# Deeper buffering for the gated-attention query, key and cross-term tiles

A Trainium2 kernel in Tile, reviewed for correctness before it was run.

## The reference

~~~python
import math
import jax
import jax.numpy as jnp
from jax import lax
import numpy as np
D_MODEL = 1024
BATCH = 1
SEQ = 1024
DEPTH = 1
DEC_BATCH = 1
DEC_SEQ = 256
PAST_LEN = 128
F32 = jnp.float32
N_MIXERS = 4
EXPAND = 2
E_WIDTH = EXPAND * D_MODEL
NORM_EPS = 1e-6
CHUNK = 64
HG_DK = 128
HG_HEADS = E_WIDTH // HG_DK
HG_DV = E_WIDTH // HG_HEADS
HY_EMB = 33
HY_BANDS = (HY_EMB - 1) // 2
HY_FH = 64
HY_INNER = 2
HY_SHORT = 3
HY_FAST_DECAY = 0.3
HY_SLOW_DECAY = 1.5
HY_TARGET = 1e-2
HY_FILTER_SCALE = 0.05
RT_HEADS = 4
RT_QK = D_MODEL
RT_DK = RT_QK // RT_HEADS
RT_DV = E_WIDTH // RT_HEADS
RT_ROPE_BASE = 10000.0
LRU_CONV = 4
LRU_BLOCKS = 16
LRU_BS = E_WIDTH // LRU_BLOCKS
LRU_C = 8.0
N_HG = len(range(0, DEPTH, N_MIXERS))
N_HY = len(range(1, DEPTH, N_MIXERS))
N_RT = len(range(2, DEPTH, N_MIXERS))
N_LRU = len(range(3, DEPTH, N_MIXERS))
kernel_name = 'hybrid_bidir_interleaved_encoder'
def _rms(x):
    return x * lax.rsqrt(jnp.mean(x * x, axis=-1, keepdims=True) + NORM_EPS)
def _flip(t):
    return jnp.flip(t, axis=1)
def _depthwise_conv(x, w, b, left):
    K, C = w.shape
    y = lax.conv_general_dilated(x, w.astype(x.dtype)[:, None, :], window_strides=(1,),
                                 padding=[(left, K - 1 - left)],
                                 dimension_numbers=('NWC', 'WIO', 'NWC'), feature_group_count=C)
    return y + b
def _to_chunks(t):
    B, L, H, d = t.shape
    return t.reshape(B, L // CHUNK, CHUNK, H, d).transpose(1, 0, 3, 2, 4)
def _from_chunks(t):
    n, B, H, C, d = t.shape
    return t.transpose(1, 0, 3, 2, 4).reshape(B, n * C, H, d)
def _gated_chunkwise(q, k, v, g):
    B, L, H, dk = q.shape
    dv = v.shape[-1]
    lower = jnp.tril(jnp.ones((CHUNK, CHUNK), dtype=bool))
    mid = CHUNK // 2
    def step(S, blk):
        qb, kb, vb, gb = blk
        b = jnp.cumsum(gb, axis=2)
        b_ref = b[:, :, mid:mid + 1]
        b_last = b[:, :, CHUNK - 1:]
        scores = jnp.einsum('bhtd,bhsd->bhts', qb * jnp.exp(b - b_ref), kb * jnp.exp(b_ref - b))
        scores = jnp.where(lower, scores, 0.0)
        o = (jnp.einsum('bhts,bhsv->bhtv', scores, vb)
             + jnp.einsum('bhtd,bhdv->bhtv', qb * jnp.exp(b), S))
        S = (jnp.exp(b_last)[:, :, 0, :, None] * S
             + jnp.einsum('bhsd,bhsv->bhdv', kb * jnp.exp(b_last - b), vb))
        return S, o
    S0 = jnp.zeros((B, H, dk, dv), F32)
    _, o = lax.scan(step, S0, (_to_chunks(q), _to_chunks(k), _to_chunks(v), _to_chunks(g)))
    return _from_chunks(o)
def _retention_chunkwise(q, k, v, log_gamma):
    B, L, H, dk = q.shape
    dv = v.shape[-1]
    pos = jnp.arange(CHUNK, dtype=F32)
    rel = pos[:, None] - pos[None, :]
    decay = jnp.where(rel >= 0, jnp.exp(log_gamma[:, None, None] * jnp.maximum(rel, 0.0)), 0.0)
    q_dec = jnp.exp(log_gamma[:, None] * (pos + 1.0))[None, :, :, None]
    k_dec = jnp.exp(log_gamma[:, None] * (CHUNK - 1.0 - pos))[None, :, :, None]
    c_dec = jnp.exp(log_gamma * CHUNK)[None, :, None, None]
    def step(R, blk):
        qb, kb, vb = blk
        scores = jnp.einsum('bhtd,bhsd->bhts', qb, kb) * decay
        o = (jnp.einsum('bhts,bhsv->bhtv', scores, vb)
             + q_dec * jnp.einsum('bhtd,bhdv->bhtv', qb, R))
        R = c_dec * R + jnp.einsum('bhsd,bhsv->bhdv', kb * k_dec, vb)
        return R, o
    R0 = jnp.zeros((B, H, dk, dv), F32)
    _, o = lax.scan(step, R0, (_to_chunks(q), _to_chunks(k), _to_chunks(v)))
    return _from_chunks(o)
def _rotary(t):
    B, L, H, d = t.shape
    inv = RT_ROPE_BASE ** (-jnp.arange(0, d, 2, dtype=F32) / d)
    ang = jnp.arange(L, dtype=F32)[:, None] * inv[None]
    cos = jnp.cos(ang)[None, :, None]
    sin = jnp.sin(ang)[None, :, None]
    t1, t2 = t[..., :d // 2], t[..., d // 2:]
    return jnp.concatenate([t1 * cos - t2 * sin, t1 * sin + t2 * cos], axis=-1)
def _hgrn2_mixer(h, lb, w_in, norm_g, w_out):
    B, L, _ = h.shape
    q, f_fw, f_bw, i, z = jnp.split(h @ w_in, 5, axis=-1)
    def heads(t):
        return t.reshape(B, L, HG_HEADS, -1)
    q = heads(jax.nn.silu(q))
    i = heads(i)
    def gate(f_raw):
        f = lb + (1.0 - lb) * jax.nn.sigmoid(f_raw)
        return heads(1.0 - f), heads(jnp.log(f))
    k_fw, g_fw = gate(f_fw)
    k_bw, g_bw = gate(f_bw)
    o = (_gated_chunkwise(q, k_fw, i, g_fw)
         + _flip(_gated_chunkwise(_flip(q), _flip(k_bw), _flip(i), _flip(g_bw))))
    o = (_rms(o) * norm_g).reshape(B, L, E_WIDTH)
    return (o * jax.nn.silu(z)) @ w_out
def _hyena_filters(L, w1, b1, w2, b2, w_out, freq):
    t = jnp.linspace(0.0, 1.0, L, dtype=F32)[:, None]
    w = 2.0 * math.pi * jnp.arange(L, dtype=F32)[:, None] / L
    bands = jnp.linspace(1e-4, HY_BANDS - 1, HY_BANDS, dtype=F32)[None]
    z = jnp.concatenate([t, jnp.cos(bands * w), -jnp.sin(bands * w)], axis=-1)
    a = jnp.sin(freq * (z @ w1 + b1))
    for j in range(HY_INNER):
        a = jnp.sin(freq * (a @ w2[j] + b2[j]))
    filt = a @ w_out
    max_decay = math.log(HY_TARGET) / HY_FAST_DECAY
    min_decay = math.log(HY_TARGET) / HY_SLOW_DECAY
    deltas = jnp.abs(jnp.linspace(min_decay, max_decay, E_WIDTH, dtype=F32))
    window = jnp.exp(-t * deltas)
    return filt[:, :E_WIDTH] * window, filt[:, E_WIDTH:] * window
def _bidir_fftconv(u, h_fw, h_bw):
    B, L, C = u.shape
    taps = jnp.concatenate([h_fw[:1] + h_bw[:1], h_fw[1:], jnp.zeros((1, C), F32), h_bw[:0:-1]], axis=0)
    u_f = jnp.fft.rfft(u, n=2 * L, axis=1)
    t_f = jnp.fft.rfft(taps, axis=0)
    return jnp.fft.irfft(u_f * t_f[None], n=2 * L, axis=1)[:, :L]
def _hyena_mixer(h, w_in, b_in, conv_w, conv_b, f_w1, f_b1, f_w2, f_b2, f_wout, f_freq, skip, w_out):
    B, L, _ = h.shape
    proj = h @ w_in + b_in
    vxx = _depthwise_conv(proj[..., :3 * E_WIDTH], conv_w, conv_b, left=HY_SHORT // 2)
    z = proj[..., 3 * E_WIDTH:]
    x0, x1, v = jnp.split(vxx, 3, axis=-1)
    h_fw, h_bw = _hyena_filters(L, f_w1, f_b1, f_w2, f_b2, f_wout, f_freq)
    u = x0 * v
    y = x1 * (_bidir_fftconv(u, h_fw, h_bw) + u * skip)
    return (y * jax.nn.silu(z)) @ w_out
def _retention_mixer(h, w_in, gn_g, w_out):
    B, L, _ = h.shape
    q, k, v, g = jnp.split(h @ w_in, [RT_QK, 2 * RT_QK, 2 * RT_QK + E_WIDTH], axis=-1)
    q = _rotary(q.reshape(B, L, RT_HEADS, RT_DK))
    k = _rotary(k.reshape(B, L, RT_HEADS, RT_DK)) * (RT_DK ** -0.5)
    v = v.reshape(B, L, RT_HEADS, RT_DV)
    head_idx = jnp.arange(RT_HEADS, dtype=F32)
    lg_fw = jnp.log1p(-jnp.exp2(-5.0 - head_idx))
    lg_bw = jnp.log1p(-jnp.exp2(-5.5 - head_idx))
    o = (_retention_chunkwise(q, k, v, lg_fw)
         + _flip(_retention_chunkwise(_flip(q), _flip(k), _flip(v), lg_bw)))
    o = _rms(o).reshape(B, L, E_WIDTH) * gn_g
    return (o * jax.nn.silu(g)) @ w_out
def _rglru_mixer(h, w_in, conv_w, conv_b, gate_w, gate_b, lam, w_out):
    B, L, _ = h.shape
    xb, z = jnp.split(h @ w_in, 2, axis=-1)
    xb = _depthwise_conv(xb, conv_w, conv_b, left=LRU_CONV // 2)
    xblk = xb.reshape(B, L, LRU_BLOCKS, LRU_BS)
    def combine(e1, e2):
        a1, b1 = e1
        a2, b2 = e2
        return a1 * a2, a2 * b1 + b2
    def direction(d, reverse):
        gates = (jnp.einsum('blnk,gnkj->gblnj', xblk, gate_w[d]).reshape(2, B, L, E_WIDTH)
                 + gate_b[d][:, None, None, :])
        r = jax.nn.sigmoid(gates[0])
        i = jax.nn.sigmoid(gates[1])
        log_a = -LRU_C * r * jax.nn.softplus(-lam[d].astype(F32))
        a = jnp.exp(log_a)
        b = jnp.sqrt(-jnp.expm1(2.0 * log_a)) * (i * xb)
        _, hs = lax.associative_scan(combine, (a, b), axis=1, reverse=reverse)
        return hs
    y = direction(0, False) + direction(1, True)
    return (y * jax.nn.silu(z)) @ w_out
def _trunk(x, c, ada_w, ada_b, norm_g, final_g, hg, hy, rt, lru):
    x = x.astype(F32)
    cs = jax.nn.silu(c.astype(F32))
    for layer in range(DEPTH):
        kind, j = layer % N_MIXERS, layer // N_MIXERS
        shift, scale, gate = jnp.split(cs @ ada_w[layer] + ada_b[layer], 3, axis=-1)
        h = _rms(x) * norm_g[layer] * (1.0 + scale[:, None]) + shift[:, None]
        if kind == 0:
            hg_lb, hg_w_in, hg_norm_g, hg_w_out = hg
            lb = jnp.cumsum(jax.nn.softmax(hg_lb.astype(F32), axis=0), axis=0)[layer]
            y = _hgrn2_mixer(h, lb, hg_w_in[j], hg_norm_g[j], hg_w_out[j])
        elif kind == 1:
            (hy_w_in, hy_b_in, hy_conv_w, hy_conv_b, hy_f_w1, hy_f_b1, hy_f_w2, hy_f_b2,
             hy_f_wout, hy_f_freq, hy_skip, hy_w_out) = hy
            y = _hyena_mixer(h, hy_w_in[j], hy_b_in[j], hy_conv_w[j], hy_conv_b[j], hy_f_w1[j],
                             hy_f_b1[j], hy_f_w2[j], hy_f_b2[j], hy_f_wout[j], hy_f_freq[j],
                             hy_skip[j], hy_w_out[j])
        elif kind == 2:
            rt_w_in, rt_gn_g, rt_w_out = rt
            y = _retention_mixer(h, rt_w_in[j], rt_gn_g[j], rt_w_out[j])
        else:
            lru_w_in, lru_conv_w, lru_conv_b, lru_gate_w, lru_gate_b, lru_lambda, lru_w_out = lru
            y = _rglru_mixer(h, lru_w_in[j], lru_conv_w[j], lru_conv_b[j], lru_gate_w[j],
                             lru_gate_b[j], lru_lambda[j], lru_w_out[j])
        x = x + gate[:, None] * y
    return _rms(x) * final_g
def setup_inputs(seed: int = 0) -> dict:
    key = jax.random.key(seed)
    ks = jax.random.split(key, 34)
    D, E = D_MODEL, E_WIDTH
    def nrm(k, shape, s):
        return s * jax.random.normal(k, shape, F32)
    a8 = jax.random.uniform(ks[32], (N_LRU, 2, E), F32, 0.9, 0.999)
    a = a8 ** (1.0 / LRU_C)
    return {
        'x_prompt': nrm(ks[0], (BATCH, SEQ, D), 1.0),
        'x_sample': nrm(ks[1], (DEC_BATCH, DEC_SEQ, D), 1.0),
        'c_prompt': nrm(ks[2], (BATCH, D), 1.0),
        'c_sample': nrm(ks[3], (DEC_BATCH, D), 1.0),
        'ada_w': nrm(ks[4], (DEPTH, D, 3 * D), 0.5 * D ** -0.5),
        'ada_b': nrm(ks[5], (DEPTH, 3 * D), 0.02),
        'norm_g': 1.0 + nrm(ks[6], (DEPTH, D), 0.02),
        'final_g': 1.0 + nrm(ks[7], (D,), 0.02),
        'hg_lb': nrm(ks[8], (DEPTH + 1, E), 0.1),
        'hg_w_in': nrm(ks[9], (N_HG, D, 5 * E), D ** -0.5),
        'hg_norm_g': 1.0 + nrm(ks[10], (N_HG, HG_DV), 0.02),
        'hg_w_out': nrm(ks[11], (N_HG, E, D), E ** -0.5),
        'hy_w_in': nrm(ks[12], (N_HY, D, 4 * E), D ** -0.5),
        'hy_b_in': nrm(ks[13], (N_HY, 4 * E), 0.02),
        'hy_conv_w': nrm(ks[14], (N_HY, HY_SHORT, 3 * E), HY_SHORT ** -0.5),
        'hy_conv_b': nrm(ks[15], (N_HY, 3 * E), 0.02),
        'hy_f_w1': nrm(ks[16], (N_HY, HY_EMB, HY_FH), HY_EMB ** -0.5),
        'hy_f_b1': nrm(ks[17], (N_HY, HY_FH), 0.1),
        'hy_f_w2': nrm(ks[18], (N_HY, HY_INNER, HY_FH, HY_FH), HY_FH ** -0.5),
        'hy_f_b2': nrm(ks[19], (N_HY, HY_INNER, HY_FH), 0.1),
        'hy_f_wout': nrm(ks[20], (N_HY, HY_FH, 2 * E), HY_FILTER_SCALE * HY_FH ** -0.5),
        'hy_f_freq': 1.0 + nrm(ks[21], (N_HY, HY_FH), 0.02),
        'hy_skip': nrm(ks[22], (N_HY, E), 0.5),
        'hy_w_out': nrm(ks[23], (N_HY, E, D), E ** -0.5),
        'rt_w_in': nrm(ks[24], (N_RT, D, 2 * RT_QK + 2 * E), D ** -0.5),
        'rt_gn_g': 1.0 + nrm(ks[25], (N_RT, E), 0.02),
        'rt_w_out': nrm(ks[26], (N_RT, E, D), E ** -0.5),
        'lru_w_in': nrm(ks[27], (N_LRU, D, 2 * E), D ** -0.5),
        'lru_conv_w': nrm(ks[28], (N_LRU, LRU_CONV, E), LRU_CONV ** -0.5),
        'lru_conv_b': nrm(ks[29], (N_LRU, E), 0.02),
        'lru_gate_w': nrm(ks[30], (N_LRU, 2, 2, LRU_BLOCKS, LRU_BS, LRU_BS), LRU_BS ** -0.5),
        'lru_gate_b': nrm(ks[31], (N_LRU, 2, 2, E), 0.02),
        'lru_lambda': jnp.log(a) - jnp.log1p(-a),
        'lru_w_out': nrm(ks[33], (N_LRU, E, D), E ** -0.5),
    }
def reference(x_prompt, x_sample, c_prompt, c_sample, ada_w, ada_b, norm_g, final_g,
              hg_lb, hg_w_in, hg_norm_g, hg_w_out,
              hy_w_in, hy_b_in, hy_conv_w, hy_conv_b, hy_f_w1, hy_f_b1, hy_f_w2, hy_f_b2,
              hy_f_wout, hy_f_freq, hy_skip, hy_w_out,
              rt_w_in, rt_gn_g, rt_w_out,
              lru_w_in, lru_conv_w, lru_conv_b, lru_gate_w, lru_gate_b, lru_lambda, lru_w_out):
    hg = (hg_lb, hg_w_in, hg_norm_g, hg_w_out)
    hy = (hy_w_in, hy_b_in, hy_conv_w, hy_conv_b, hy_f_w1, hy_f_b1, hy_f_w2, hy_f_b2,
          hy_f_wout, hy_f_freq, hy_skip, hy_w_out)
    rt = (rt_w_in, rt_gn_g, rt_w_out)
    lru = (lru_w_in, lru_conv_w, lru_conv_b, lru_gate_w, lru_gate_b, lru_lambda, lru_w_out)
    y_prompt = _trunk(x_prompt, c_prompt, ada_w, ada_b, norm_g, final_g, hg, hy, rt, lru).astype(x_prompt.dtype)
    y_sample = _trunk(x_sample, c_sample, ada_w, ada_b, norm_g, final_g, hg, hy, rt, lru).astype(x_sample.dtype)
    return (y_prompt, y_sample)
_drawn_inputs = setup_inputs
def setup_inputs(seed=0):
    import zlib
    import numpy as np
    out = dict(_drawn_inputs(seed))
    spreads = {}
    factors = {'ada_b': 3.372, 'norm_g': 8.0, 'final_g': 2.863, 'hg_lb': 8.0, 'hg_norm_g': 8.0}
    for name, (base, spread) in spreads.items():
        noise = np.random.default_rng([zlib.crc32(name.encode()), seed]).standard_normal(out[name].shape)
        drawn = base * np.exp(spread * noise) if base else spread * noise
        out[name] = jnp.asarray(drawn.astype(out[name].dtype))
    for name, factor in factors.items():
        out[name] = (out[name] * factor).astype(out[name].dtype)
    return out
~~~

## The kernel before

This version deadlocked:

~~~text
DeadlockException: Deadlock detected!
Tile aa1_1_2335 (needed by I-2336, InstMemset from kernel.py::496) is waiting for a slot of tag 'aa_512' of pool 'pp' (bufs=2); all of that tag's slots are held by aa0_0_1586, aa0_1_1497.
Tile aa1_2_2531 (needed by I-2532, InstMemset from kernel.py::496) is waiting for a slot of tag 'aa_256' of pool 'pp' (bufs=1); all of that tag's slots are held by aa0_2_1704.
Tile awg2_1604 (needed by I-1605, InstDMACopy from kernel.py::287) is waiting for a slot of tag 'raw' of pool 'wp' (bufs=2); all of that tag's slots are held by awg0_1510, awg1_1521.
Tile qe0_1_1_1262 (needed by I-1266, InstTensorTensor from kernel.py::409) is waiting for a slot of tag 'qe_512' of pool 'pp' (bufs=2); all of that tag's slots are held by qe0_0_0_817, qe0_0_1_840.
Tile qe0_1_2_1308 (needed by I-1312, InstTensorTensor from kernel.py::409) is waiting for a slot of tag 'qe_256' of pool 'pp' (bufs=1); all of that tag's slots are held by qe0_0_2_863.
Tile xx0_1_1_1265 (needed by I-1276, InstTensorTensor from kernel.py::421) is waiting for a slot of tag 'xx_512' of pool 'pp' (bufs=2); all of that tag's slots are held by xx0_0_0_820, xx0_0_1_843.
Tile xx0_1_2_1311 (needed by I-1322, InstTensorTensor from kernel.py::421) is waiting for a slot of tag 'xx_256' of pool 'pp' (bufs=1); all of that tag's slots are held by xx0_0_2_866.
If the tiles on a line above must be live at the same time, raise bufs= for their tag or give some of them another tag.
[cut]
~~~

~~~python
import itertools
from contextlib import ExitStack
import concourse.bass as bass
import concourse.tile as tile
from concourse import bass_utils, mybir
from concourse.masks import make_identity
from concourse._compat import with_exitstack
F32 = mybir.dt.float32
F32R = mybir.dt.float32r
U8 = mybir.dt.uint8
U32 = mybir.dt.uint32
AF = mybir.ActivationFunctionType
ALU = mybir.AluOpType
PE = mybir.EngineType.PE
PSUM = bass.MemoryType.PSUM
DRAM = bass.MemoryType.DRAM
P = 128
D = 1024
KT = D // P
E = 2048
NH = 16
TP = 1024
TS = 256
T = TP + TS
NT = T // P
C = 64
EPS = 1e-6
SEGS = ((0, 512), (512, 512), (1024, 256))
HP = 400
LAG = (2.4,2.4)
PACE = (1.5, 1.5)
LAG_LAST = 4.0
PACE_LAST = 1.1
PACE_TAIL = 1.15
LEAD = 4
FIRST = (0, 8)
LAST = (7, 9)
@with_exitstack
def kernel_body(
    ctx: ExitStack,
    tc: tile.TileContext,
    x_prompt: bass.AP,
    x_sample: bass.AP,
    c_prompt: bass.AP,
    c_sample: bass.AP,
    ada_w: bass.AP,
    ada_b: bass.AP,
    norm_g: bass.AP,
    final_g: bass.AP,
    hg_lb: bass.AP,
    hg_w_in: bass.AP,
    hg_norm_g: bass.AP,
    hg_w_out: bass.AP,
    y_prompt: bass.AP,
    y_sample: bass.AP,
):
    nc = tc.nc
    pe, act, dve, pool, sp = nc.tensor, nc.scalar, nc.vector, nc.gpsimd, nc.sync
    w_in = hg_w_in[0].rearrange("(k p) n -> p k n", p=P)
    xs = [x_prompt[0, j * P:(j + 1) * P, :] for j in range(TP // P)] + \
         [x_sample[0, j * P:(j + 1) * P, :] for j in range(TS // P)]
    ys = [y_prompt[0, j * P:(j + 1) * P, :] for j in range(TP // P)] + \
         [y_sample[0, j * P:(j + 1) * P, :] for j in range(TS // P)]
    const = ctx.enter_context(tc.tile_pool(name="const", bufs=1))
    dram = ctx.enter_context(tc.tile_pool(name="dram", bufs=1, space=DRAM))
    ps = ctx.enter_context(tc.tile_pool(name="ps", bufs=1, space=PSUM))
    u_dram = dram.tile([P, NH - 1, T], F32, name="u_dram")
    u_last = dram.tile([P, 1, T], F32, name="u_last")
    gate_dram = dram.tile([2, D], F32, name="gate_dram")
    def pj_bank(name):
        return ps.tile([P, 512], F32, tag="pj", bufs=3, name=name)
    def tu_bank(name):
        return ps.tile([P, 512], F32, tag="tu", bufs=2, name=name)
    ident = const.tile([P, P], F32, name="ident")
    make_identity(nc, ident)
    eps_t = const.tile([P, 1], F32, name="eps_t")
    pool.memset(eps_t, EPS)
    ones_r = const.tile([P, P], F32R, name="ones_r")
    dve.memset(ones_r.bitcast(F32), 1.0 / P)
    lbT = const.tile([P, 2 * NH + 1], F32, name="lbT")
    f_scale = const.tile([P, NH], F32, name="f_scale")
    f_bias = const.tile([P, NH], F32, name="f_bias")
    k_bias = const.tile([P, NH], F32, name="k_bias")
    k_scale = const.tile([P, NH], F32, name="k_scale")
    ng_half = const.tile([P, 1], F32, name="ng_half")
    mod = const.tile([P, 2, KT, 2], F32, name="mod")
    csT = const.tile([P, KT, 2], F32, name="csT")
    wp = tc.alloc_tile_pool(name="wp", bufs=1, side="right")
    hpool = tc.alloc_tile_pool(name="hpool", bufs=1, side="right")
    h_hi = [hpool.tile([P, KT, sl], F32R, name=f"h_hi{i}") for i, (_, sl) in enumerate(SEGS)]
    h_lo = [hpool.tile([P, KT, sl], F32R, name=f"h_lo{i}") for i, (_, sl) in enumerate(SEGS)]
    def load_raw(src, name):
        raw = wp.tile([P, 1024], F32, tag="raw", bufs=2, name=f"{name}_r")
        a, b = src.shape[1], src.shape[2]
        sp.dma_start(raw.rearrange("p (a b) -> p a b", a=a), src)
        return raw, name, a
    def split_w(raw, name, a):
        hi = wp.tile([P, 1024], F32R, tag="whi", bufs=3, name=f"{name}_h")
        lo = wp.tile([P, 1024], F32R, tag="wlo", bufs=3, name=f"{name}_l")
        act.copy(hi, raw)
        pool.tensor_tensor(lo, raw, hi.bitcast(F32), ALU.subtract)
        return (hi.rearrange("p (a b) -> p a b", a=a), lo.rearrange("p (a b) -> p a b", a=a))
    order = []
    for e in range(NH):
        if e % 2 == 0:
            order += [("q", e), ("ff", e), ("v", e), ("fb", e), ("z", e)]
        else:
            order += [("ff", e), ("q", e), ("fb", e), ("z", e)]
    col = {"q": 0, "ff": E, "fb": 2 * E, "z": 4 * E}
    ready = {}
    def fetch_raw(i):
        kind, e = order[i]
        if kind == "v":
            return [load_raw(w_in[:, 4 * j:4 * j + 4, 3 * E + e * P:3 * E + (e + 2) * P], f"wv{e}_{j}")
                    for j in range(2)]
        c = col[kind] + e * P
        return load_raw(w_in[:, :, c:c + P], f"w{kind}{e}")
    def split(i, raw):
        ready[i] = [split_w(*r) for r in raw] if order[i][0] == "v" else split_w(*raw)
    def fetch(i):
        if i < len(order):
            split(i, fetch_raw(i))
    p0 = tc.alloc_tile_pool(name="p0", bufs=1)
    ada3 = ada_w[0].rearrange("(k p) n -> p k n", p=P)
    xT = [p0.tile([P, KT, sl], F32, name=f"xT{i}") for i, (_, sl) in enumerate(SEGS)]
    xts, p_acc, aws, raws, mrows = {}, {}, {}, {}, {}
    def load_x(j):
        xts[j] = p0.tile([P, D], F32, tag="xj", bufs=4, name=f"xj{j}")
        sp.dma_start(xts[j], xs[j])
    def load_mod(r, pieces=range(4)):
        for k0, i in [(0, 0), (0, 1), (4, 0), (4, 1)][pieces[0]:pieces[-1] + 1]:
            aws[r, k0, i] = p0.tile([P, 4, 256], F32, tag="aw", bufs=7, name=f"aw{r}_{k0}_{i}")
            sp.dma_start(aws[r, k0, i], ada3[:, k0:k0 + 4, i * D + r * 256:i * D + (r + 1) * 256])
    def norm_x(j):
        xj = xts[j]
        sq = p0.tile([P, D], F32, tag="sq", bufs=1, name=f"sq{j}")
        ssum = p0.tile([P, 1], F32, tag="ssum", bufs=4, name=f"ssum{j}")
        rst = p0.tile([P, 1], F32, tag="rst", bufs=4, name=f"rst{j}")
        act.activation(sq, xj, AF.Square, accum_out=ssum)
        act.activation(rst, ssum, AF.Sqrt, bias=eps_t, scale=1.0 / D)
        dve.reciprocal(rst, rst)
        dve.tensor_scalar_mul(xj, xj, rst)
    def transpose_x(j):
        xj = xts[j]
        si = min(j // 4, 2)
        c = slice(j * P - SEGS[si][0], (j + 1) * P - SEGS[si][0])
        for h in range(2):
            xp = ps.tile([P, 512], F32, tag=("tu", "sc")[h], bufs=2, name=f"xp{j}_{h}")
            for i in range(4):
                k = 4 * h + i
                pe.transpose(xp[:, i * P:(i + 1) * P], xj[:, k * P:(k + 1) * P], ident)
            (act.copy if h else dve.tensor_copy)(
                xT[si][:, 4 * h:4 * h + 4, c], xp.rearrange("p (i c) -> p i c", i=4))
    def make_h(si, r):
        grp = 0 if SEGS[si][0] < TP else 1
        hv = [xT[si][:, k, :] for k in (2 * r, 2 * r + 1)]
        hi = [h_hi[si][:, k, :] for k in (2 * r, 2 * r + 1)]
        lo = [h_lo[si][:, k, :] for k in (2 * r, 2 * r + 1)]
        shift, scale = [[mod[:, s, k, grp:grp + 1] for k in (2 * r, 2 * r + 1)] for s in range(2)]
        act.activation(hv[0], hv[0], AF.Identity, bias=shift[0], scale=scale[0])
        dve.tensor_scalar(hv[1], hv[1], scale[1], shift[1], ALU.mult, ALU.add)
        dve.tensor_copy(hi[0], hv[0])
        act.copy(hi[1], hv[1])
        pool.tensor_tensor(lo[0], hv[0], hi[0].bitcast(F32), ALU.subtract)
        dve.tensor_tensor(lo[1], hv[1], hi[1].bitcast(F32), ALU.subtract)
    def mod_mm(r):
        acc = mod_ps[:, (r % 2) * 256:(r % 2) * 256 + P]
        for k in range(KT):
            for j in range(4):
                pe.matmul(acc[32 * j:32 * j + 2], csT[:, k, :],
                          aws[r, k // 4 * 4, j // 2][:, k % 4, (j % 2) * P:(j % 2 + 1) * P],
                          start=k == 0, stop=k == KT - 1)
        mrows[r] = p0.tile([P, P], F32, tag="mrow", bufs=2, name=f"mrow{r}")
        dve.tensor_copy(mrows[r], acc)
    def mod_tr(r):
        tr = mod_ps[:, (r % 2) * 256 + P:(r % 2 + 1) * 256]
        pe.transpose(tr, mrows[r], ident)
        i2 = slice(2 * r, 2 * r + 2)
        dst = mod[:, :, i2, :]
        dve.tensor_tensor(dst, tr.rearrange("p (s i r) -> p s i r", s=2, r=32)[:, :, :, 0:2],
                          abT[:, :2, i2].broadcast_to([P, 2, 2, 2]), ALU.add)
        dve.scalar_tensor_tensor(dst[:, 1], dst[:, 1], 1.0, abT[:, 2, i2].broadcast_to([P, 2, 2]),
                                 ALU.add, ALU.mult)
    def first_project(r, accs):
        for i, si in accs:
            hi, lo = ready[i]
            for k in (2 * r, 2 * r + 1):
                for n, (a, h) in enumerate(((hi, h_hi), (hi, h_lo), (lo, h_hi))):
                    pe.matmul(p_acc[i, si], a[:, k, :], h[si][:, k, :],
                              start=k == n == 0, stop=k == KT - 1 and n == 2)
    with tc.manual_schedule():
        crow = p0.tile([2 * KT, P], F32, name="crow")
        sp.dma_start(crow[:KT], c_prompt.rearrange("o (k p) -> (o k) p", p=P))
        sp.dma_start(crow[KT:], c_sample.rearrange("o (k p) -> (o k) p", p=P))
        lbrow = p0.tile([2 * NH + 1, P], F32, name="lbrow")
        sp.dma_start(lbrow[:2 * NH], hg_lb.rearrange("l (h p) -> (l h) p", p=P))
        sp.dma_start(lbrow[2 * NH:], hg_norm_g)
        abn = p0.tile([24, P], F32, name="abn")
        sp.dma_start(abn[:16], ada_b[0, :2 * D].rearrange("(a p) -> a p", p=P))
        sp.dma_start(abn[16:], norm_g.rearrange("o (a p) -> (o a) p", p=P))
        for j in range(4):
            load_x(j)
        raws[0] = fetch_raw(0)
        lb_ps = tu_bank("lb_ps")
        pe.transpose(lb_ps[:, 96:112], crow, ident[:16, :16])
        act.activation(csT, lb_ps[:, 96:112].rearrange("p (c k) -> p k c", c=2), AF.Silu)
        pe.transpose(lb_ps[:, :2 * NH + 1], lbrow, ident[:2 * NH + 1, :2 * NH + 1])
        pe.transpose(lb_ps[:, 64:88], abn, ident[:24, :24])
        dve.tensor_copy(lbT, lb_ps[:, :2 * NH + 1])
        abT = p0.tile([P, 3, KT, 1], F32, name="abT")
        dve.tensor_copy(abT, lb_ps[:, 64:88].rearrange("p (s i o) -> p s i o", s=3, o=1))
        mod_ps = ps.tile([P, 512], F32, tag="ob", bufs=1, name="mod_ps")
        dve.memset(mod_ps, 0.0)
        def row(j):
            if j + 2 < 8:
                norm_x(j + 2)
            transpose_x(j)
            if j + 4 < NT:
                load_x(j + 4)
        norm_x(0)
        norm_x(1)
        for j in range(8):
            row(j)
            if j == 2:
                split(0, raws[0])
            if j == 3:
                load_mod(0)
                raws[1] = fetch_raw(1)
            if j == 5:
                load_mod(1, (0, 1, 2))
            if j == 6:
                split(1, raws[1])
        mod_mm(0)
        load_mod(1, (3,))
        mod_tr(0)
        make_h(0, 0)
        make_h(1, 0)
        for i in range(2):
            p_acc[i, 0] = pj_bank(f"pf{i}_0")
        norm_x(8)
        norm_x(9)
        first_project(0, ((0, 0), (1, 0)))
        row(8)
        row(9)
        for i in range(2):
            p_acc[i, 1] = ps.tile([P, 512], F32, tag="sc", bufs=2, name=f"pf{i}_1")
        make_h(2, 0)
        for i in range(2):
            p_acc[i, 2] = tu_bank(f"pf{i}_2")[:, :256]
        for r in range(1, 4):
            mod_mm(r)
            if r < 3:
                load_mod(r + 1)
            first_project(r - 1, ((0, 1),))
            mod_tr(r)
            if r == 3:
                raws[2] = fetch_raw(2)
                wv = [split_w(*raws[2][0])]
            for si in range(3):
                make_h(si, r)
            first_project(r - 1, ((1, 1), (0, 2), (1, 2)))
            if r < 3:
                first_project(r, ((0, 0), (1, 0)))
        first_project(3, ((0, 0), (0, 1), (0, 2), (1, 0)))
        ready[2] = wv + [split_w(*raws[2][1])]
        first_project(3, ((1, 1), (1, 2)))
        e0 = p0.tile([P, NH], F32, name="e0")
        e1 = p0.tile([P, NH], F32, name="e1")
        mx = p0.tile([P, NH], F32, name="mx")
        dve.tensor_tensor(mx, lbT[:, :NH], lbT[:, NH:2 * NH], ALU.max)
        dve.tensor_tensor(e0, lbT[:, :NH], mx, ALU.subtract)
        dve.tensor_tensor(e1, lbT[:, NH:2 * NH], mx, ALU.subtract)
        act.activation(e0, e0, AF.Exp)
        act.activation(e1, e1, AF.Exp)
        dve.tensor_tensor(e1, e1, e0, ALU.add)
        dve.reciprocal(e1, e1)
        dve.tensor_tensor(e0, e0, e1, ALU.mult)
        dve.tensor_scalar(f_scale, e0, -0.5, 0.5, ALU.mult, ALU.add)
        dve.tensor_tensor(f_bias, e0, f_scale, ALU.add)
        dve.tensor_scalar_mul(k_bias, f_scale, 0.5)
        dve.tensor_scalar_mul(k_scale, f_scale, -0.5)
        dve.tensor_scalar_mul(ng_half, lbT[:, 2 * NH:2 * NH + 1], 0.5)
    def gate_rows():
        aws, acc = {}, []
        def load(k):
            aws[k] = wp.tile([P, 1024], F32, tag="raw", bufs=2, name=f"awg{k}")
            sp.dma_start(aws[k], ada_w[0, k * P:(k + 1) * P, 2 * D:])
        def step(k):
            if k == 0:
                acc.append(pj_bank("gacc"))
            for j in range(4):
                pe.matmul(acc[0][32 * j:32 * j + 2, :256], csT[:, k, :], aws[k][:, j * 256:(j + 1) * 256],
                          start=k == 0, stop=k == KT - 1)
            if k < KT - 1:
                load(k + 1)
                return
            grow = pp.tile([P, 512], F32, tag="kt", bufs=2, name="grow")
            gb_ = grow[:, 256:]
            dve.memset(gb_, 0.0)
            for j in range(4):
                for c in range(2):
                    sp.dma_start(gb_[32 * j + c:32 * j + c + 1],
                                 ada_b[:, 2 * D + j * 256:2 * D + (j + 1) * 256])
            for j in range(4):
                r = slice(32 * j, 32 * j + 2)
                dve.tensor_tensor(grow[r, :256], gb_[r], acc[0][r, :256], ALU.add)
                sp.dma_start(gate_dram[:, j * 256:(j + 1) * 256], grow[32 * j:32 * j + 2, :256])
        load(0)
        return [lambda k=k: step(k) for k in range(KT)]
    p0.release()
    pp = tc.alloc_tile_pool(name="pp", bufs=1, reuse_waits="tile")
    reset = pp.tile([P, 512], U8, name="reset")
    pool.memset(reset, 1)
    pool.memset(reset.rearrange("p (n c) -> p n c", c=C)[:, :, 0:1], 0)
    m_fw = pp.tile([P, P], F32, name="m_fw")
    m_bw = pp.tile([P, P], F32, name="m_bw")
    pool.memset(m_fw, 1.0)
    pool.memset(m_bw, 1.0)
    pool.affine_select(m_fw, m_fw, pattern=[[1, P]], compare_op=ALU.is_ge, fill=0.0,
                       base=0, channel_multiplier=-1)
    pool.affine_select(m_bw, m_bw, pattern=[[-1, P]], compare_op=ALU.is_ge, fill=0.0,
                       base=0, channel_multiplier=1)
    a_bw = pp.tile([P, 4, P], F32, name="a_bw")
    pool.memset(a_bw, 0.0)
    def t4(tag, bufs, name, si, dt=F32):
        w = SEGS[si][1]
        return pp.tile([P, w], dt, tag=f"{tag}_{w}", bufs=bufs[0] if w == 512 else bufs[1], name=name)
    def chunks(t):
        return t.rearrange("p (n c) -> p n c", c=C)
    def halves(t):
        return t.rearrange("p (n a c) -> p n a c", a=2, c=C)
    v_t, g_t, k_t, q_t, z_t = {}, {}, {}, {}, {}
    f_t, dec_t, a_t, s_t = {}, {}, {}, {}
    def evac_gate(d):
        def f(e, si, acc):
            g = t4("g", (6, 3), f"g{e}_{d}_{si}", si)
            ins = act.activation(g, acc, AF.Tanh, scale=0.5)
            k = t4("k", (3, 2), f"k{e}_{d}_{si}", si)
            pool.tensor_scalar(k, g, k_scale[:, e:e + 1], k_bias[:, e:e + 1], ALU.mult, ALU.add)
            g_t[e, d, si], k_t[e, d, si] = g, k
            return ins
        return f
    def evac_silu(tag, dst):
        def f(e, si, acc):
            t = t4(tag, (3, 1) if tag == "q" else (3, 1), f"{tag}{e}_{si}", si)
            ins = act.activation(t, acc, AF.Tanh, scale=0.5)
            dve.scalar_tensor_tensor(t, t, 1.0, acc, ALU.add, ALU.mult)
            dst[e, si] = t
            return ins
        return f
    evac = {"q": evac_silu("q", q_t), "z": evac_silu("z", z_t), "ff": evac_gate(0), "fb": evac_gate(1)}
    seg_order = {"q": (0, 1, 2), "z": (1, 0, 2), "ff": (0, 1, 2), "fb": (1, 0, 2)}
    def project(kind, e, w, segs):
        hi, lo = w
        for si in segs:
            s0, sl = SEGS[si]
            acc = pj_bank(f"p{kind}{e}_{si}")
            n = 0
            for k in range(KT):
                for a, h in ((hi, h_hi), (hi, h_lo), (lo, h_hi)):
                    pe.matmul(acc[:, :sl], a[:, k, :], h[si][:, k, :],
                              start=n == 0, stop=n == 3 * KT - 1)
                    n += 1
                if k == KT - 1:
                    with tc.high_priority(offset=HP):
                        last = evac[kind](e, si, acc[:, :sl])
                yield 0.65 * sl / 512
            if kind == "q" and (e, 0, si) in f_t:
                queries(e, 0, si)
        if kind in ("ff", "fb") and (len(segs) == 3 or segs == (2,)):
            with tc.issue_after(last.ins):
                gates(e, 0 if kind == "ff" else 1)
    def project_v(e, w):
        for t in range(NT):
            acc = pj_bank(f"pv{e}_{t}")
            si = min(t // 4, 2)
            c = slice(t * P - SEGS[si][0], (t + 1) * P - SEGS[si][0])
            n = 0
            for k in range(KT):
                hi, lo = w[k // 4]
                for h, a in ((h_hi, hi), (h_hi, lo), (h_lo, hi)):
                    pe.matmul(acc[:, :2 * P], h[si][:, k, c], a[:, k % 4, :],
                              start=n == 0, stop=n == 3 * KT - 1)
                    n += 1
                if k == KT - 1:
                    with tc.high_priority(offset=HP):
                        v = pp.tile([P, 2 * P], F32, tag="v", bufs=10, name=f"vt{e}_{t}")
                        dve.tensor_copy(v, acc[:, :2 * P])
                        v_t[e, t] = v[:, :P]
                        v_t[e + 1, t] = v[:, P:]
                yield 0.33
    def gates(e, d):
        for si in seg_order["ff" if d == 0 else "fb"]:
            g = g_t[e, d, si]
            act.activation(g, g, AF.Ln, bias=f_bias[:, e:e + 1], scale=f_scale[:, e:e + 1])
        mid, last = (32, 63) if d == 0 else (31, 0)
        ca, cb = (0, 1) if d == 0 else (1, 0)
        for si in seg_order["ff" if d == 0 else "fb"]:
            s0, sl = SEGS[si]
            nb, nch = sl // P, sl // C
            g, k = g_t[e, d, si], k_t.pop((e, d, si))
            gs = g if d == 0 else g[:, ::-1]
            dve.tensor_tensor_scan(gs, reset[:, :sl], gs, 0.0, ALU.mult, ALU.add)
            qe = t4("qe", (2, 1), f"qe{e}_{d}_{si}", si)
            ke = t4("ke", (2, 1), f"ke{e}_{d}_{si}", si)
            ku = t4("ku", (2, 1), f"ku{e}_{d}_{si}", si)
            xx = t4("xx", (2, 1), f"xx{e}_{d}_{si}", si)
            g3 = chunks(g)
            dve.tensor_tensor(chunks(qe), g3, g3[:, :, mid:mid + 1].broadcast_to([P, nch, C]), ALU.subtract)
            dve.tensor_tensor(chunks(ku), g3[:, :, last:last + 1].broadcast_to([P, nch, C]), g3, ALU.subtract)
            act.activation(ke, qe, AF.Exp, scale=-1.0)
            act.activation(qe, qe, AF.Exp)
            act.activation(ku, ku, AF.Exp)
            act.activation(g, g, AF.Exp)
            g4, k4, u4, x4 = (halves(t) for t in (g, k, ku, xx))
            dec = pp.tile([P, nb, 2, 1], F32, tag="dec", bufs=4, name=f"dec{e}_{d}_{si}")
            dve.tensor_copy(dec, g4[:, :, :, last:last + 1])
            ds_ = pp.tile([P, nb], F32, tag="decs", bufs=8, name=f"decs{e}_{d}_{si}")
            dve.tensor_tensor(ds_, dec[:, :, 0, 0], dec[:, :, 1, 0], ALU.mult)
            dec_t[e, d, si] = ds_
            dve.tensor_tensor(x4[:, :, ca], u4[:, :, ca], k4[:, :, ca], ALU.mult)
            pool.tensor_tensor(u4[:, :, ca], x4[:, :, ca], dec[:, :, cb].broadcast_to([P, nb, C]), ALU.mult)
            dve.tensor_tensor(u4[:, :, cb], u4[:, :, cb], k4[:, :, cb], ALU.mult)
            (pool if e == NH - 1 and d == 1 else dve).tensor_tensor(ke, ke, k, ALU.mult)
            f_t[e, d, si] = (qe, ke, ku, x4, dec)
            if (e, si) in q_t:
                queries(e, d, si)
    def queries(e, d, si):
        nb = SEGS[si][1] // P
        ca, cb = (0, 1) if d == 0 else (1, 0)
        qe, _, _, x4, dec = f_t[e, d, si]
        q, g4 = q_t[e, si], halves(g_t[e, d, si])
        q4 = halves(q)
        dve.tensor_tensor(x4[:, :, cb], g4[:, :, cb], q4[:, :, cb], ALU.mult)
        pool.tensor_tensor(g4[:, :, cb], x4[:, :, cb], dec[:, :, ca].broadcast_to([P, nb, C]), ALU.mult)
        dve.tensor_tensor(g4[:, :, ca], g4[:, :, ca], q4[:, :, ca], ALU.mult)
        dve.tensor_tensor(qe, qe, q, ALU.mult)
    def attention(e):
        kts, sc_bank = {}, {}
        def used(d, si):
            b0 = SEGS[si][0] // P
            return [(b, b - b0) for b in range(b0, b0 + SEGS[si][1] // P) if b not in (LAST, FIRST)[d]]
        def keys(d, si):
            ku = f_t[e, d, si][2]
            bl = used(d, si)
            tp = tu_bank(f"kt{e}_{d}_{si}")
            for b, i in bl:
                c = slice(i * P, (i + 1) * P)
                pe.transpose(tp[:, c], ku[:, c], ident)
            kt = pp.tile([P, 512], F32, tag="kt", bufs=2, name=f"kts{e}_{d}_{si}")
            c = slice(bl[0][1] * P, (bl[-1][1] + 1) * P)
            dve.tensor_copy(kt[:, c], tp[:, c])
            kts[d, si] = kt
        def states(d, si):
            kt = kts[d, si]
            bl = used(d, si)
            up = tu_bank(f"up{e}_{d}_{si}")
            for b, i in bl if d == 0 else bl[::-1]:
                c = slice(i * P, (i + 1) * P)
                pe.matmul(up[:, c], kt[:, c], v_t[e, b], start=True, stop=True)
            for b, i in bl if d == 0 else bl[::-1]:
                c = slice(i * P, (i + 1) * P)
                s = pp.tile([P, P], F32, tag=f"s{d}", bufs=8, name=f"s{e}_{d}_{b}")
                if b in (FIRST, LAST)[d]:
                    dve.tensor_copy(s, up[:, c])
                else:
                    dve.scalar_tensor_tensor(s, s_t[d, b], dec_t[e, d, si][:, i:i + 1], up[:, c],
                                             ALU.mult, ALU.add)
                s_t[d, b + (1, -1)[d]] = s
        def scores(si):
            nb = SEGS[si][1] // P
            sps = [next(sc_ring), next(sc_ring)]
            f = [f_t[e, d, si] for d in (0, 1)]
            def diag(d, i, c):
                qe, ke = f[d][0], f[d][1]
                o = i * P + c * C
                pe.matmul(sps[d][c * C:(c + 1) * C, i, c * C:(c + 1) * C],
                          ke[:, o:o + C], qe[:, o:o + C], start=True, stop=True)
            def cross(d, i):
                x4 = f[d][3]
                ca, cb = (0, 1) if d == 0 else (1, 0)
                pe.matmul(sps[d][ca * C:(ca + 1) * C, i, cb * C:(cb + 1) * C],
                          x4[:, i, ca], x4[:, i, cb], start=True, stop=True)
            for i in range(nb):
                diag(0, i, 0)
                diag(0, i, 1)
                diag(1, i, 0)
                diag(1, i, 1)
                cross(0, i)
                cross(1, i)
            sc_bank[0] = sps[1]
            mshape = [P, nb, P]
            dve.memset(sps[0][32:64, :nb, 0:32], 0.0)
            dve.memset(sps[0][96:128, :nb, 64:96], 0.0)
            a_t[si] = t4("aa", (2, 1), f"aa{e}_{si}", si)
            pool.memset(a_t[si], 0.0)
            dve.copy_predicated(a_t[si].rearrange("p (n c) -> p n c", c=P),
                                m_fw.bitcast(U32).unsqueeze(1).broadcast_to(mshape), sps[0][:, :nb])
            dve.memset(sps[1][0:32, :nb, 32:64], 0.0)
            dve.memset(sps[1][64:96, :nb, 96:128], 0.0)
            dve.copy_predicated(a_bw[:, :nb], m_bw.bitcast(U32).unsqueeze(1).broadcast_to(mshape),
                                sps[1][:, :nb])
            pool.tensor_tensor(a_t[si].rearrange("p (n c) -> p n c", c=P),
                               a_t[si].rearrange("p (n c) -> p n c", c=P), a_bw[:, :nb], ALU.add)
        obs, mss, left = {}, {}, {}
        def outs(*bs):
            for b in bs:
                out(b)
        def out(b):
            si = min(b // 4, 2)
            s0, sl = SEGS[si]
            i = b - s0 // P
            if si not in obs:
                if si == 2:
                    obs[si] = sc_bank[0][:, 2:].rearrange("p n c -> p (n c)")
                else:
                    obs[si] = ps.tile([P, 512], F32, tag="ob", bufs=1, name=f"ob{e}_{si}")
                left[si] = sl // P
            ob = obs[si]
            c = slice(i * P, (i + 1) * P)
            ops = [(v_t[e, b], a_t[si][:, c])]
            if b not in FIRST:
                ops.append((s_t[0, b], g_t[e, 0, si][:, c]))
            if b not in LAST:
                ops.append((s_t[1, b], g_t[e, 1, si][:, c]))
            for n, (l, r) in enumerate(ops):
                pe.matmul(ob[:, c], l, r, start=n == 0, stop=n == len(ops) - 1)
            left[si] -= 1
            if left[si] == 0:
                tail = e == NH - 1 and si == 2
                rs = pp.tile([P, 512], F32, tag="kt" if tail else "rs", bufs=2 if tail else 1,
                             name=f"rs{e}_{si}")[:, :sl]
                sh = pp.tile([P, 512], F32R, tag="sh", bufs=1, name=f"sh{e}_{si}")[:, :sl]
                sl_ = pp.tile([P, 512], F32R, tag="sl", bufs=1, name=f"sl{e}_{si}")[:, :sl]
                u = z_t.pop((e, si))
                act.activation(rs, ob[:, :sl], AF.Square)
                dve.tensor_copy(sh, rs)
                dve.tensor_tensor(sl_, rs, sh.bitcast(F32), ALU.subtract)
                dve.scalar_tensor_tensor(u, ob[:, :sl], ng_half, u, ALU.mult, ALU.mult)
                mss[si] = (sh, sl_, u, rs)
        def norm(si):
            s0, sl = SEGS[si]
            sh, slo, u, rs = mss[si]
            ms = tu_bank(f"ms{e}_{si}")
            pe.matmul(ms[:, :sl], ones_r, sh, start=True, stop=False)
            pe.matmul(ms[:, :sl], ones_r, slo, start=False, stop=True)
            act.activation(rs, ms[:, :sl], AF.Ln, bias=eps_t)
            act.activation(rs, rs, AF.Exp, scale=-0.5)
            pool.tensor_tensor(u, u, rs, ALU.mult)
            dst = u_dram[:, e, s0:s0 + sl] if e < NH - 1 else u_last[:, 0, s0:s0 + sl]
            sp.dma_start(dst, u)
        return [lambda f=f, a=a: f(*a) for f, a in (
            (keys, (0, 0)), (keys, (0, 1)), (states, (0, 0)), (keys, (0, 2)), (states, (0, 1)),
            (states, (0, 2)), (keys, (1, 1)), (scores, (1,)), (keys, (1, 0)), (states, (1, 1)),
            (scores, (0,)), (outs, (4, 5)), (outs, (6, 7)), (keys, (1, 2)), (states, (1, 0)),
            (scores, (2,)), (outs, (0, 1)), (norm, (1,)), (outs, (2, 3)), (states, (1, 2)),
            (outs, (9,)), (norm, (0,)), (outs, (8,)))], lambda: norm(2)
    def pace_of(e):
        return PACE_LAST if e == NH - 1 else PACE[e % 2]
    def piece(todo):
        with tc.high_priority(offset=HP):
            todo.pop(0)()
    HALF = NH // 2
    wo_h, wo_l, ub, y_acc = {}, {}, {}, {}
    def load_wo(pl, e):
        wo_h[e] = pl.tile([P, D], F32R, name=f"wo_h{e}")
        wo_l[e] = pl.tile([P, D], F32R, name=f"wo_l{e}")
        raw = pa.tile([P, D], F32, tag="wraw", bufs=3, name=f"wo{e}_r")
        sp.dma_start(raw, hg_w_out[0, e * P:(e + 1) * P, :])
        act.copy(wo_h[e], raw)
        (pool if e % 2 == 0 and e < HALF or e % 4 == 3 and e >= HALF else dve).tensor_tensor(wo_l[e], raw, wo_h[e].bitcast(F32), ALU.subtract)
    def load_u(j, half):
        pl, bufs = (pb, 2) if half else (pa, 3)
        ur = pa.tile([P, HALF, P], F32, tag="ur", bufs=3, name=f"ur{j}_{half}")
        uh = pl.tile([P, HALF, P], F32R, tag="uh", bufs=bufs, name=f"uh{j}_{half}")
        ul = pl.tile([P, HALF, P], F32R, tag="ul", bufs=bufs, name=f"ul{j}_{half}")
        c = slice(j * P, (j + 1) * P)
        if half:
            sp.dma_start(ur[:, :HALF - 1], u_dram[:, HALF:, c])
            sp.dma_start(ur[:, HALF - 1:], u_last[:, :, c])
        else:
            sp.dma_start(ur, u_dram[:, :HALF, c])
        act.copy(uh, ur)
        dve.tensor_tensor(ul, ur, uh.bitcast(F32), ALU.subtract)
        ub[j, half] = (uh, ul)
    y_tags = ("pj", "pj", "pj", "sc", "sc", "ob", "tu", "tu")
    y_bufs = {"pj": 3, "tu": 2, "sc": 2, "ob": 1}
    def y_bank(j, n):
        if (j, n) not in y_acc:
            tag = y_tags[(2 * j + n) % 8]
            y_acc[j, n] = ps.tile([P, 512], F32, tag=tag, bufs=y_bufs[tag], name=f"y{j}_{n}")
        return y_acc[j, n]
    def y_mm(j, ns, e):
        uh, ul = ub[j, e // HALF]
        for u, w, first, last in ((uh, wo_h, True, False), (uh, wo_l, False, False), (ul, wo_h, False, True)):
            for n in ns:
                pe.matmul(y_bank(j, n), u[:, e % HALF, :], w[e][:, n * 512:(n + 1) * 512],
                          start=first and e == 0, stop=last and e == NH - 1)
    def y_ahead():
        for e in range(HALF):
            for j, n in ((0, 0), (0, 1), (1, 0)):
                y_mm(j, (n,), e)
                yield 0.65
    with tc.manual_schedule(engines={PE}):
        for i in range(2):
            ready.pop(i)
            for si in (0, 1, 2):
                with tc.high_priority(offset=HP):
                    last = evac[order[i][0]](0, si, p_acc[i, si][:, :SEGS[si][1]])
        gates(0, 0)
        sc_banks = [ps.tile([P, 4, P], F32, tag="sc", bufs=2, name=f"sc{i}") for i in range(2)]
        for t in sc_banks:
            dve.memset(t, 0.0)
        sc_ring = itertools.cycle(sc_banks)
        todo, held, extra = [], None, []
        credit, credit2, owner = 0.0, 0.0, 0
        for i, (kind, e) in enumerate(order):
            if i < 2:
                continue
            w = ready.pop(i)
            if kind == "v":
                gen = project_v(e, w)
            else:
                gen = project(kind, e, w, seg_order[kind])
            fetch(i + 1)
            if (kind, e) == ("ff", 1):
                extra = gate_rows()
            pace = pace_of(owner)
            for dt in gen:
                credit += dt
                credit2 += dt
                if todo and credit >= pace:
                    piece(todo)
                    credit -= pace
                if extra and credit2 >= 4.0:
                    extra.pop(0)()
                    credit2 = 0.0
            if kind == "fb":
                while todo:
                    piece(todo)
                todo, late = attention(e)
                if held:
                    todo.insert(3, held)
                held = late
                owner = e
                credit = pace_of(e) - (LAG_LAST if e == NH - 1 else LAG[e % 2])
        hpool.release()
        wp.release()
        pa = tc.alloc_tile_pool(name="pa", bufs=1, side="right", reuse_waits="tile")
        with tc.high_priority(offset=1500):
            load_u(0, 0)
            load_wo(pa, 0)
        load_wo(pa, 1)
        load_u(1, 0)
        for e in range(2, HALF):
            load_wo(pa, e)
        load_u(2, 0)
        todo.append(held)
        for _ in range(LEAD):
            piece(todo)
        credit = 0.0
        for dt in y_ahead():
            credit += dt
            if len(todo) > 1 and credit >= PACE_TAIL:
                piece(todo)
                credit -= PACE_TAIL
        while len(todo) > 1:
            piece(todo)
        for e in range(HALF):
            y_mm(1, (1,), e)
        piece(todo)
        pp.release()
        pb = tc.alloc_tile_pool(name="pb", bufs=1, reuse_waits="tile")
        for e in range(HALF, NH):
            load_wo(pb, e)
        load_u(0, 1)
        load_u(1, 1)
        fg = pb.tile([P, D], F32, name="fg")
        sp.dma_start(fg, final_g.partition_broadcast(P))
        gb = pb.tile([P, D], F32, name="gb")
        for e in range(HALF):
            y_mm(2, (0, 1), e)
        load_u(3, 0)
        for e in range(HALF):
            y_mm(3, (0, 1), e)
        for j in range(NT):
            if j in FIRST:
                sp.dma_start(gb, gate_dram[FIRST.index(j), :].partition_broadcast(P))
            xj = pa.tile([P, D], F32, tag="wraw", bufs=3, name=f"xj2_{j}")
            sp.dma_start(xj, xs[j])
            if 0 < j and j + 3 < NT:
                load_u(j + 3, 0)
            if j == 0:
                for e in range(HALF, NH):
                    y_mm(0, (0, 1), e)
                    y_mm(1, (0, 1), e)
            elif j == NT - 1:
                for n in range(2):
                    for e in range(NH):
                        y_mm(j, (n,), e)
            elif j > 1:
                for e in range(HALF if j < 4 else 0, NH):
                    y_mm(j, (0, 1), e)
            if j + 2 < NT:
                load_u(j + 2, 1)
            yt = pb.tile([P, D], F32, tag="yt", bufs=1, name=f"yt{j}")
            ssum = pb.tile([P, 2], F32, tag="ssum2", bufs=2, name=f"ssum2_{j}")
            for n in range(2):
                c = slice(n * 512, (n + 1) * 512)
                dve.tensor_tensor(yt[:, c], y_bank(j, n), gb[:, c], ALU.mult)
                dve.tensor_tensor(yt[:, c], yt[:, c], xj[:, c], ALU.add)
                act.activation(y_bank(j, n), yt[:, c], AF.Square, accum_out=ssum[:, n:n + 1])
            rst = pb.tile([P, 1], F32, tag="rst2", bufs=2, name=f"rst2_{j}")
            dve.tensor_tensor(rst, ssum[:, 0:1], ssum[:, 1:2], ALU.add)
            act.activation(rst, rst, AF.Sqrt, bias=eps_t, scale=1.0 / D)
            dve.reciprocal(rst, rst)
            for n in range(2):
                c = slice(n * 512, (n + 1) * 512)
                dve.scalar_tensor_tensor(yt[:, c], yt[:, c], rst, fg[:, c], ALU.mult, ALU.mult)
                sp.dma_start(ys[j][:, c], yt[:, c])
        pb.release()
        pa.release()
_INS = ['x_prompt', 'x_sample', 'c_prompt', 'c_sample', 'ada_w', 'ada_b', 'norm_g', 'final_g',
        'hg_lb', 'hg_w_in', 'hg_norm_g', 'hg_w_out']
_OUTS = [((1, TP, D), 'float32'), ((1, TS, D), 'float32')]
def kernel(**inputs):
    import numpy as _np
    import concourse.bacc as _bacc
    import concourse.tile as _tile
    from concourse import mybir as _mybir
    from concourse.bass_utils import run_bass_kernel_spmd as _run
    nc = _bacc.Bacc("TRN2", target_bir_lowering=False, num_devices=1)
    arrays, args = {}, []
    for name in _INS:
        a = _np.ascontiguousarray(inputs[name])
        arrays[f"in_{name}_dram"] = a
        args.append(nc.dram_tensor(f"in_{name}_dram", a.shape, _mybir.dt.from_np(a.dtype), kind="ExternalInput").ap())
    for i, (shape, dtype) in enumerate(_OUTS):
        dt = _mybir.dt.from_np(_np.dtype(dtype))
        args.append(nc.dram_tensor(f"out_{i}_dram", shape, dt, kind="ExternalOutput").ap())
    with _tile.TileContext(nc) as tc:
        kernel_body(tc, *args)
    r = _run(nc, [arrays], core_ids=[0])
    return tuple(r.results[0][f"out_{i}_dram"] for i in range(len(_OUTS)))
~~~

## The change

The previous build deadlocked because `qe`, `ke` and `xx` had room for only one scan direction, while `scores` reads the forward and backward tiles of a segment together. The change adds `QK = (4, 2)` and uses it for these three tags. All four 512-wide tiles and both 256-wide tiles of a head can then be live at once. `ku`, which `keys` consumes one direction at a time, keeps `(2, 1)`.

~~~diff
--- before.py
+++ after.py
@@ -32,8 +32,9 @@
 LAG_LAST = 4.0
 PACE_LAST = 1.1
 PACE_TAIL = 1.15
 LEAD = 4
+QK = (4, 2)
 FIRST = (0, 8)
 LAST = (7, 9)
 @with_exitstack
 def kernel_body(
@@ -400,12 +401,12 @@
             nb, nch = sl // P, sl // C
             g, k = g_t[e, d, si], k_t.pop((e, d, si))
             gs = g if d == 0 else g[:, ::-1]
             dve.tensor_tensor_scan(gs, reset[:, :sl], gs, 0.0, ALU.mult, ALU.add)
-            qe = t4("qe", (2, 1), f"qe{e}_{d}_{si}", si)
-            ke = t4("ke", (2, 1), f"ke{e}_{d}_{si}", si)
+            qe = t4("qe", QK, f"qe{e}_{d}_{si}", si)
+            ke = t4("ke", QK, f"ke{e}_{d}_{si}", si)
             ku = t4("ku", (2, 1), f"ku{e}_{d}_{si}", si)
-            xx = t4("xx", (2, 1), f"xx{e}_{d}_{si}", si)
+            xx = t4("xx", QK, f"xx{e}_{d}_{si}", si)
             g3 = chunks(g)
             dve.tensor_tensor(chunks(qe), g3, g3[:, :, mid:mid + 1].broadcast_to([P, nch, C]), ALU.subtract)
             dve.tensor_tensor(chunks(ku), g3[:, :, last:last + 1].broadcast_to([P, nch, C]), g3, ALU.subtract)
             act.activation(ke, qe, AF.Exp, scale=-1.0)
~~~

## The check

The check is the build for the chip, then a run in the instruction-level simulator with its race detector on. The run must end, and the outputs must be finite and agree with the reference within bounds. The ways it can end:

A. it passes
B. a data race: two accesses to the same memory (SBUF, PSUM or DRAM) that nothing orders, a PSUM bank conflict among them
C. a semaphore race: a wait that different increments can meet, or an increment or clear that is not ordered with a wait and can change what the wait sees
D. deadlock or hang: instructions wait on each other for ever, whether the build finds the cycle, the simulator stops, or the run times out
E. NaN or inf turns up in an output or on the way
F. wrong values: finite, but they differ from the reference by more than the check allows
G. a read of memory that was never written or still holds another tile's data, or an access out of bounds
H. the build refuses the kernel: no space, an operand or instruction that the hardware rules do not allow, or a check of the builder such as low-precision accumulation
I. the chip stops the program with an error

## The review, before the run

The change touches slot counts only. Instructions, shapes and dtypes are unchanged. The two questions are whether the slot cycle is gone and whether the larger pool fits.

**Slots of `qe`, `ke`, `xx`.** `scores(si)` reads `f_t[e, d, si] for d in (0, 1)`, so both directions must be live. One head writes four 512-wide tiles and two 256-wide tiles per tag. The old `(2, 1)` could never hold them, and `(4, 2)` holds exactly one head. `gates(e+1, 0)` then waits for `scores(1)` and `scores(2)` of head e. Those pieces stand in PE order and need nothing from head e+1.

**`ku` at `(2, 1)`.** Only the transposes in `keys` read it on PE. `keys(0,0)`, `keys(0,1)` and `keys(0,2)` all precede the backward `keys` that need the freed slots. This is safe.

**Other slots.**
- `g` at `(6, 3)` holds one head plus the next forward direction. After `fb(e)` with e even, z, ff and q give about 39 units of credit. The 23 pieces, 24 with the held `norm(2)` of the head before, take about 34.5 to 36 at pace 1.5, so `outs` runs before `fb(e+1)` needs slots.
- `kt` never has more than two tiles live in the listed piece order.
- `s0` and `s1` need 8 tiles per head and have 8.
- `aa`, `q`, `dec` and `v` clear once the gates can advance.

The reported cycle looks broken.

**SBUF space, bytes per partition.** This is the least trusted place.
- `const`: `ident` 512, `ones_r` 512, `lbT` 160 and small tiles, about 1,696.
- `hpool`: `h_hi` and `h_lo`, 2 × 8 × 1280 × 4 = 81,920.
- `wp`: `raw` 2, `whi` 3 and `wlo` 3 slots of 4,096 = 32,768.
- `pp`, fixed tiles (`reset`, `m_fw`, `m_bw`, `a_bw`): 3,584.
- `pp`, `g` 15,360, `k` 8,192, `q` 7,168, `z` 7,168, `v` 10,240.
- `pp`, `ku` 5,120, `aa` 5,120, `kt` 4,096, `s0` and `s1` 8,192, `rs`/`sh`/`sl` 6,144, `dec` and `decs` 384.
- `pp`, `qe`, `ke` and `xx`: formerly 2×2048 + 1024 = 5,120 each; now 4×2048 + 2×1024 = 10,240 each.

`pp` was 96,128 and is now 111,488. `const`, `hpool` and `wp` add 116,384 beside it, so the total goes from 212,512 to 227,872.

The Trainium skill's SBUF page gives 224 KiB active per partition, less 16 KiB for the DMA descriptor scratch, so about 208 KiB or 212,992 bytes. The old layout fitted with 480 bytes to spare. The new one is 14,880 over. It would fit only if most of the scratch were not reserved.

Other phases suggest the same ceiling. `p0` with seven `aw` buffers totals about 209,600, and an eighth would overflow 208 KiB. The `pb` phase is about 210,720, and a second `yt` buffer would overflow it.

Nothing is released in exchange. `hpool` and `wp` stay allocated through the whole head loop, under `pp`. When they are released, `pa` takes the same 114,688 bytes while `pp` is still open, so the tail overflows by the same amount.

**PSUM.** `pj` 3, `tu` 2, `sc` 2 and `ob` 1 make 8 banks. Unchanged.

**Ordering and races.** Tile derives all waits from accesses, and the change adds no hand-written synchronisation. More slots remove waits for slots of these tags.

**Uninitialised reads.** The `sc` banks are zeroed before the loop. `a_bw` and `aa` are zeroed before `copy_predicated`. In `keys` only the used columns are copied. Safe.

**Numerics.** The hi/lo float32r splits and the mid-chunk reference for the exponentials are untouched.

The expected first failure is the allocator finding that `pp` does not fit between `const` on the left and `wp`/`hpool` on the right. A remaining slot cycle would matter only if the scheduler ran before that check.

Chances: A 5%, B 1%, C 1%, D 7%, E 1%, F 2%, G 1%, H 81%, I 1%.

Forecast: H.

## The result

The version was refused by the build.

~~~text
ValueError: Not enough space for pool "pp" with 108.875 kb per partition, max_allocated=0 in MemoryType.SB. There was 94.1875 kb per partition left
  Pool allocated at kernel.py:312
  line 743, in kernel: kernel_body(tc, *args)
~~~

## The repair

A later version passed the same check. Against the failing version:

~~~diff
--- before.py
+++ after.py
@@ -730,7 +730,7 @@
     import concourse.tile as _tile
     from concourse import mybir as _mybir
     from concourse.bass_utils import run_bass_kernel_spmd as _run
-    nc = _bacc.Bacc("TRN2", target_bir_lowering=False, num_devices=1)
+    nc = _bacc.Bacc("TRN2", target_bir_lowering=False, num_devices=1, dynamic_dma_scratch_size=1024)
     arrays, args = {}, []
     for name in _INS:
         a = _np.ascontiguousarray(inputs[name])
~~~

## Why

**The fault.** The change raises three tags of pool `pp` from `(2, 1)` to `QK = (4, 2)`: `qe`, `ke` and `xx`. A 512-wide F32 slot takes 2,048 bytes per partition and a 256-wide slot takes 1,024. Each tag therefore grows from 2 × 2,048 + 1,024 = 5,120 bytes to 4 × 2,048 + 2 × 1,024 = 10,240. The three together add 15,360 bytes, and nothing is taken away elsewhere.

**The arithmetic of the message.** The larger pool is 111,488 bytes, which is exactly the tool's 108.875 kb. The pool before the change was 96,128 bytes, or 93.875 kb. The tool reports 94.1875 kb left, or 96,448 bytes. The old pool fitted with 320 bytes to spare, and the new one is 15,040 bytes too large.

The space left is what the other live pools leave. `hpool` holds 81,920 bytes and `wp` holds 32,768, and both stay open through the head loop, beside `const`. If the budget is 224 KiB less a 16 KiB scratch, or 212,992 bytes, then 212,992 − 114,688 − 96,448 = 1,856 bytes are taken by everything else. The listed `const` tiles come to about 1,696. The remaining 160 bytes are not explained by the code shown.

The quoted frame is `kernel_body(tc, *args)`. The error came while the body was being traced, before the schedule is made at the exit of the `TileContext`. The failing build therefore never reached the slot check that had stopped the version before.

**The repair.** It is one argument, `dynamic_dma_scratch_size=1024`. The Trainium skill's SBUF page describes a 16 KiB per-partition carveout that holds the descriptor rings of software-generated DMAs. If that is the default here and the argument counts bytes per partition, shrinking it to 1 KiB frees 15,360 bytes. The space left becomes 96,448 + 15,360 = 111,808, and `pp` fits with 320 bytes to spare again. The freed space equals the growth of the pool to the byte.

On that reading the change gives the tiles real space rather than silencing a check. Every DMA written in the kernel is an `sp.dma_start`. The skill's DMA page says that DMAs issued from SP are hardware-generated and keep no descriptor ring in SBUF, so the listed code does not use what was given up. What `make_identity` does inside is not shown.

**What has nothing to do with it.** `ku` at `(2, 1)` is unchanged and passed. The pacing constants, PSUM banks and numerics play no part. `QK = (4, 2)` is not an error in itself: the repaired version keeps it and passes. That run also shows that the enlarged tags, with no other slot count altered, are enough to end the earlier deadlock.

**What is not settled.** No run separates the three tags, so whether smaller counts for one of them would avoid the deadlock is open (not run). The default scratch size is inferred from the skill page and the matching numbers, not printed by the tool.

## On a chip

The build stops, so no program exists that could do harm on a chip. The 224 KiB of active SBUF per partition on the skill's SBUF page would hold the tiles (about 228,032 of 229,376 bytes); what they collide with is the space reserved for DMA descriptors. The skill pages name software-generated DMA as the user of that reserve, and the kernel's own DMAs are all issued from `sp`; whether anything else would write there on a chip was not run.

## The review in hindsight

The forecast was right. The deciding step was the byte count per pool: "`pp` was 96,128 and is now 111,488", set against 208 KiB with `const`, `hpool` and `wp` open at the same time. The figure 111,488 is the tool's 108.875 kb exactly.

It also checked that nothing pays for the growth ("Nothing is released in exchange"), and it used the tight fit of other phases as a second sign that the scratch was reserved.

One number was slightly off. "The old layout fitted with 480 bytes to spare" should be 320, and "14,880 over" should be 15,040. Against a 208 KiB budget, some 160 bytes outside its count were missed. With a shortfall of nearly 15 KiB this could not change the outcome, but the same error would matter when judging a repair whose margin is only 320 bytes.

Its view that "The reported cycle looks broken" could not be tested by the failing build. The repaired run, with the same slot counts, bears it out.

## What to carry to other kernels

When a deadlock over slots is cured by raising `bufs`, multiply the added slots by their bytes and compare the sum with the space left beside every pool open at that moment. Here three tags cost 15,360 bytes where 320 were free. Subtract the reserved DMA scratch from the budget. Before shrinking it, check which engine issues the DMAs, those of called helpers included, because by the skill pages that carveout holds the descriptor rings of software-generated DMAs, which GpSimd issues.
